# A change to a kernel

A Trainium2 kernel in raw Bass. Each change is traced through the code before it is run; then its result is given, and at the end why.

## The inputs

From the reference program:

~~~python
D_MODEL = 1024
BATCH = 1
SEQ = 512
DEPTH = 2
GRID_W = 64
CTX_LEN = 256
EPS = 1e-6
F32 = jnp.float32
A_HEADS = 4
A_HEAD_DIM = 64
A_WIDTH = A_HEADS * A_HEAD_DIM
A_CHUNK = 128
B_HEADS = 8
B_NOPE = 64
B_ROPE = 32
B_QK = B_NOPE + B_ROPE
B_V = 64
B_WIDTH = B_HEADS * B_V
B_Q_RANK = 256
B_KV_RANK = 128
B_QBLOCK = 128
ROPE_THETA = 10000.0
C_HEADS = 4
C_DK = 64
C_DV = 64
C_KWIDTH = C_HEADS * C_DK
C_WIDTH = C_HEADS * C_DV
C_CHUNK = 64
D_MIX = A_WIDTH + B_WIDTH + C_WIDTH
IN_SPLITS = (A_WIDTH, A_WIDTH, B_Q_RANK, B_KV_RANK, B_ROPE, C_KWIDTH, C_KWIDTH, C_KWIDTH, C_WIDTH, C_WIDTH)
D_IN = sum(IN_SPLITS)
SPLIT_IDX = tuple(sum(IN_SPLITS[:i + 1]) for i in range(len(IN_SPLITS) - 1))
P_HEADS = 8
P_KEY_DIM = 256
P_N_KEYS = 128
P_N_EXPERTS = P_N_KEYS * P_N_KEYS
P_TOPK = 16
P_TOKEN_BLOCK = 128
kernel_name = 'hybrid_dit_gmlp_mla_hgrn2_peer'
_drawn_inputs = setup_inputs
def setup_inputs(seed: int = 0) -> dict:
    key = jax.random.key(seed)
    ks = jax.random.split(key, 26)
    def nrm(k, shape, scale=1.0):
        return jax.random.normal(k, shape, dtype=F32) * scale
    def gain(k, shape):
        return 1.0 + 0.02 * jax.random.normal(k, shape, dtype=F32)
    return {
        'x': nrm(ks[0], (BATCH, SEQ, D_MODEL)),
        'c': nrm(ks[1], (BATCH, D_MODEL)),
        'ctx': nrm(ks[2], (BATCH, CTX_LEN, D_MODEL)),
        'c_ctx': nrm(ks[3], (D_MODEL,)),
        'ln1_w': gain(ks[4], (DEPTH, D_MODEL)),
        'ln2_w': gain(ks[5], (DEPTH, D_MODEL)),
        'w_mod': nrm(ks[6], (DEPTH, D_MODEL, 6 * D_MODEL), 0.5 * D_MODEL ** -0.5),
        'b_mod': nrm(ks[7], (DEPTH, 6 * D_MODEL), 0.02),
        'w_in': nrm(ks[8], (DEPTH, D_MODEL, D_IN), D_MODEL ** -0.5),
        'w_out': nrm(ks[9], (DEPTH, D_MIX, D_MODEL), D_MIX ** -0.5),
        'a_norm_w': gain(ks[10], (DEPTH, A_WIDTH)),
        'a_w_s': nrm(ks[11], (DEPTH, A_HEADS, A_CHUNK, A_CHUNK), A_CHUNK ** -0.5),
        'a_b_s': gain(ks[12], (DEPTH, A_HEADS, A_CHUNK)),
        'b_q_norm_w': gain(ks[13], (DEPTH, B_Q_RANK)),
        'b_w_uq': nrm(ks[14], (DEPTH, B_Q_RANK, B_HEADS * B_QK), B_Q_RANK ** -0.5),
        'b_kv_norm_w': gain(ks[15], (DEPTH, B_KV_RANK)),
        'b_w_ukv': nrm(ks[16], (DEPTH, B_KV_RANK, B_HEADS * (B_NOPE + B_V)), B_KV_RANK ** -0.5),
        'b_q_head_norm_w': gain(ks[17], (DEPTH, B_QK)),
        'b_k_head_norm_w': gain(ks[18], (DEPTH, B_QK)),
        'c_lb_logits': nrm(ks[19], (DEPTH, 2, C_KWIDTH)),
        'c_out_norm_w': gain(ks[20], (DEPTH, C_DV)),
        'p_w_q': nrm(ks[21], (DEPTH, D_MODEL, P_HEADS * P_KEY_DIM), D_MODEL ** -0.5),
        'p_sub_keys': nrm(ks[22], (DEPTH, P_HEADS, 2, P_N_KEYS, P_KEY_DIM // 2), (P_KEY_DIM // 2) ** -0.5),
        'p_u': nrm(ks[23], (DEPTH, P_N_EXPERTS, D_MODEL), D_MODEL ** -0.5),
        'p_v': nrm(ks[24], (DEPTH, P_N_EXPERTS, D_MODEL), 1.0),
    }
def setup_inputs(seed=0):
    import zlib
    import numpy as np
    out = dict(_drawn_inputs(seed))
    spreads = {}
    factors = {'a_norm_w': 2.968,
     'a_b_s': 3.076,
     'b_q_norm_w': 7.634,
     'b_kv_norm_w': 4.848,
     'b_q_head_norm_w': 7.867,
     'b_k_head_norm_w': 6.51,
     'c_out_norm_w': 3.658}
    for name, (base, spread) in spreads.items():
        noise = np.random.default_rng([zlib.crc32(name.encode()), seed]).standard_normal(out[name].shape)
        drawn = base * np.exp(spread * noise) if base else spread * noise
        out[name] = __import__('jax').numpy.asarray(drawn.astype(out[name].dtype))
    for name, factor in factors.items():
        out[name] = (out[name] * factor).astype(out[name].dtype)
    return out
~~~

## The kernel

This version passes the check below. Parts that the changes do not touch are left out, as marked.

~~~python
from collections import defaultdict
from contextlib import ExitStack
import numpy as np
import concourse.bass as bass
from concourse import mybir
P = 128
DEPTH = 2
D = 1024
KD = D // P
NCTX, NLAT = 256, 512
T = NCTX + NLAT
NTT = T // P
# ... lines 13 to 28 left out
MOD_TILES = 6 * KD
MOD_FIRST = 2 * KD
MOD_LATER = DEPTH * MOD_TILES - MOD_FIRST
MOD_FRONT, MOD_OWN = 8, 32
MOD_NEXT = MOD_LATER - MOD_FRONT - MOD_OWN
MOD_AFTER = (20, 7, 7, 6)
IN_TILES, OUT_TILES, WQ_TILES, EXPERT_TILES = 18, 8, 16, 256
LAYER_TILES = IN_TILES + OUT_TILES + WQ_TILES + EXPERT_TILES
# ... lines 37 to 42 stand in the diff
PT_SLOTS = 3
PT_PAIRS = (BH * 4, BH * 3)
NEGMAX = 52
RINGS = (5, 6)
GROUPS = TB // 4
PAR = {"ln1": 0, "ln2": 8, "bqn": 16, "bkvn": 18, "qhw": 19, "khw": 20, "qrw": 21, "krw": 22, "conorm": 23}
NPAR = 24
# ... lines 50 to 67 left out
def segs_of(layer, context_too):
    return (LAT, CTX) if context_too or layer < DEPTH - 1 else (LAT,)
# ... lines 70 to 75 left out
    def upto(self, sem, k=1):
        self.n[sem] += k
        return self.at(sem, self.n[sem])
# ... lines 79 to 88 left out
def build_program(nc, mod_pairs, mod_tiles, tiles, x_in, consts, params, bmod, cond, cond_rows, arow, aws, bw, keys, lblog, rope, expert_pairs, rows0, rows1, gates, out):
    sem_ctx = ExitStack()
    def semaphore(name):
        return sem_ctx.enter_context(nc.semaphore(name))
# ... lines 93 to 112 left out
    hi_done = semaphore("hi_done")
    lo_done = semaphore("lo_done")
    tile_passed = semaphore("tile_passed")
    psum_V_full = semaphore("psum_V_full")
# ... lines 117 to 123 stand in the diff
    cond_ready = semaphore("cond_ready")
    lb_exp = semaphore("lb_exp")
    mod_landed = [semaphore("mod_landed%d" % m) for m in range(MOD_SLOTS)]
    mod_passed = semaphore("mod_passed")
    mod_added = semaphore("mod_added")
    mod_ready = semaphore("mod_ready")
    sq_ready = semaphore("sq_ready")
# ... lines 131 to 178 left out
    cond_landed = semaphore("cond_landed")
    cond_rows_ready = semaphore("cond_rows_ready")
    mix_lo = semaphore("mix_lo")
    mix_ready = semaphore("mix_ready")
    x_ready = semaphore("x_ready")
# ... lines 184 to 197 left out
    def place(name, shape, dt=F32, offset=None):
        size = int(np.prod(shape[1:])) * 4
        if offset is None:
            offset = at[0]
            at[0] += (size + 31) // 32 * 32
        return nc.alloc_sbuf_tensor_at(name, shape, dt, offset=offset)
    xT = place("xT", [P, KD, T])
    raw = place("raw", [P, RAW, D])
    SH = at[0]
    split_hi = place("split_hi", [P, SPLIT, KD, P], F32R)
    split_lo = place("split_lo", [P, SPLIT, KD, P], F32R)
    HB = at[0]
    h_hi = place("h_hi", [P, KD, T], F32R)
    h_lo = place("h_lo", [P, KD, T], F32R)
    CW = consts.shape[1]
    cst = place("cst", [P, CW])
    mod = place("mod", [P, DEPTH * MOD_TILES, 2])
    modA = place("modA", [P, DEPTH, 2, KD, 2])
    par = place("par", [P, DEPTH, NPAR])
    bm = place("bm", [P, DEPTH * MOD_TILES])
    lb = place("lb", [P, 8, 4])
    c_raw = place("c_raw", [P, KD, 2])
    small = place("small", [P, 160])
    first_key = place("first_key", [P, 4, 2])
    ident2 = place("ident2", [P, HALF])
    RB = at[0]
    assert RB + 75520 <= nc.sbuf_usable_end, (RB + 75520, nc.sbuf_usable_end)
    def in_r(name, offset, shape, dt=F32):
        assert offset + int(np.prod(shape[1:])) * 4 <= nc.sbuf_usable_end - RB, name
        return place(name, shape, dt, RB + offset)
    o = [0]
    def const(w):
        o[0] += w
        return cst[:, o[0] - w:o[0]]
    ident, ones, bones, iota = const(P), const(P), const(P), const(P)
    iota16 = const(TOPK)
    masks = const(NLB * 64).rearrange("p (l t) -> p l t", l=NLB)
    resets = const(T + 1)
    assert o[0] == CW
    a_wsT = in_r("a_wsT", 71424, [P, 4, P])
    a_bias = in_r("a_bias", 73472, [P, 2, P])
    a_norm = in_r("a_norm", 74496, [P, 256])
    mod_w = in_r("mod_w", 0, [P, MOD_SLOTS, 2, KD, P])
    sq = in_r("sq", 0, [P, 2, T])
    root = in_r("root", 6144, [P, T])
    tmp = in_r("tmp", 9216, [P, 2, T])
    au = in_r("au", 0, [P, 2, T])
    av = in_r("av", 6144, [P, NTT, 256])
    bq = in_r("bq", 12288, [P, 2, T])
# ... lines 247 to 256 left out
    mixF = place("mixF", [P, KD, T], F32, HB)
    HL = HB + KD * T * 4
    av_sq = place("av_sq", [P, NTT, 256], F32, HL)
    vn = place("vn", [P, NTT, 256], F32, HL + 6144)
    cb = place("cb", [P, 4, T], F32, HB + 6144)
    states = place("states", [P, 4, NTT, P], F32, HL)
    khT = place("khT", [P, NTT, 4, P], F32, HL + 12288)
    lvls = (place("lvl0", [P, 2, NLB, P], F32, HL + 12288), place("lvl1", [P, 2, NLB, P], F32, SH),
            place("lvl2", [P, 2, NLB, P], F32, SH + 8192))
# ... lines 266 to 272 left out
    vt = place("vt", [P, NTT, BH // 2, 3 * BV], F32, SH)
    qn = in_r("qn", 52224, [P, 2, T])
    kn = in_r("kn", 58368, [P, 2, T])
    q_sq = place("q_sq", [P, T], F32, HL + 18432)
    k_sq = place("k_sq", [P, T], F32, HL + 21504)
    b_sq = in_r("b_sq", 39936, [P, 3, T])
    q_raw = place("q_raw", [P, T], F32, HL)
    q_rot = place("q_rot", [P, T], F32, HL + 3072)
    k_raw = place("k_raw", [P, T], F32, HL + 6144)
# ... lines 282 to 284 left out
    cond_r = place("cond_r", [P, 2, D], F32, SH + 18432)
    mod_prod = place("mod_prod", [P, D], F32, SH + 18432 + 8192)
    mod_sum = place("mod_sum", [P, MOD_OWN, 2], F32, SH + 18432 + 12288)
# ... lines 288 to 330 left out
    psV = nc.alloc_psum_tensor("psV", [P, 4, 512], F32)
# ... lines 332 to 359 left out
    def _(pe):
        seen = Counts()
# ... lines 362 to 379 left out
        def feature_tile(ring, segs, banks=2):
            w = next_tile()
            ps, full, free = (psA, psum_A_full, psum_A_free) if ring == "A" else (psV, psum_V_full, psum_V_free)
# ... lines 383 to 402 left out
        def sum_rows(segs, matrix, src, steps=1, rows=P):
            f = seen.bank(psum_A_free)
            pe.wait_ge(psum_A_free, seen.upto(psum_A_free, 2))
            for b, (s, n, _) in enumerate(segs):
                for k in range(steps):
                    ins = mm(psA[0:rows, f + b, 0:n], matrix, src(k)[:, s:s + n], k == 0, k == steps - 1,
                             last=k == steps - 1)
            ins.then_inc(psum_A_full, 2)
# ... lines 411 to 417 stand in the diff
                        ins = nc.tensor.matmul(psV[:, f, 4 * m + 2 * j:4 * m + 2 * j + 2], mod_w[:, m, j, c], c_raw[:, c],
                                               start=c == 0, stop=c == KD - 1)
            ins.then_inc(psum_V_full, 4)
        def norm(l, which):
            segs = segs_of(l, which == 0)
            f = seen.bank(psum_A_free)
            pe.wait_ge(psum_A_free, seen.upto(psum_A_free, 2))
            for k in range(KD):
# ... lines 426 to 433 left out
        def mod_tile(dst, slot):
            pe.wait_ge(raw_landed[slot], seen.upto(raw_landed[slot], 16))
            for c in range(KD):
                ins = nc.tensor.matmul(dst, raw[:, slot, c * P:(c + 1) * P], c_raw[:, c], start=c == 0, stop=c == KD - 1)
# ... lines 438 to 442 left out
                    feature_tile("A", both if t in (4, 5) or 8 <= t < 12 else own)
                else:
                    token_tile(own if t < 16 else both)
        def gated_mlp(l):
# ... lines 447 to 449 left out
            for hp in range(2):
                f = seen.bank(psum_V_free)
                pe.wait_ge(psum_V_free, seen.upto(psum_V_free, 2))
                for b, (s, n, _) in enumerate(segs):
                    for t in range(n // P):
                        tt = s // P + t
                        for hd in range(2):
                            h = 2 * hp + hd
                            ins = mm(psV[64 * hd:64 * hd + 64, f + b, t * P:(t + 1) * P], vn[:, tt, 64 * h:64 * h + 64],
                                     a_wsT[:, h], True, True, last=hd == 1)
                ins.then_inc(psum_V_full, 2)
        def hgrn(l):
# ... lines 462 to 479 left out
            for i in range(NTT - 1):
                f = seen.bank(psum_V_free)
                pe.wait_ge(psum_V_free, seen.upto(psum_V_free, 2))
# ... lines 483 to 491 left out
            def scores(u):
# ... lines 493 to 496 left out
                pe.wait_ge(psum_V_free, seen.upto(psum_V_free, 2))
# ... lines 498 to 509 left out
            def output(u, fo):
# ... lines 511 to 527 left out
                if end:
# ... lines 529 to 531 left out
                    pe.sem_inc(att_used, 1)
# ... lines 533 to 536 left out
            pe.wait_ge(psum_V_full, seen.n[psum_V_free])
            pe.sem_inc(unit_passed, 1)
# ... lines 539 to 548 left out
        def attention(l):
# ... lines 550 to 614 left out
            pe.wait_ge(psum_V_free, seen.n[psum_V_free] + 4)
# ... lines 616 to 675 left out
                feature_tile("V", segs_of(l, False))
        def route(l):
            segs = segs_of(l, False)
            pe.wait_ge(keys_landed, seen.upto(keys_landed, 16))
            def score(t):
                pe.wait_ge(q_ready, seen.upto(q_ready))
                f = seen.bank(psum_V_free)
                pe.wait_ge(psum_V_free, seen.upto(psum_V_free, 2))
# ... lines 684 to 689 left out
                feature_tile("A", segs)
# ... lines 691 to 702 left out
            if l == 0:
                f = seen.bank(psum_V_free)
                pe.wait_ge(psum_V_free, seen.upto(psum_V_free, 2))
# ... lines 706 to 722 left out
            if l == 0:
                modulate(MOD_NEXT - mod_done[0])
                pe.wait_ge(mod_passed, MOD_LATER)
                pe.sem_inc(psum_V_full, 2)
# ... lines 727 to 743 left out
        def experts(l):
# ... lines 745 to 770 left out
            def superblock(first=False, end=False):
# ... lines 772 to 782 left out
                apply_v(v0, 0, range(4, len(pieces)), first)
# ... lines 784 to 796 left out
            pe.wait_ge(psum_V_free, seen.n[psum_V_free] + 4)
            apply_u(next_tile())
            apply_u(next_tile())
            superblock(first=True)
# ... lines 801 to 811 left out
            for j, (_, count) in enumerate(GATHERED[l]):
                for k in range(KD):
                    y_ = y_token(j)[:, k]
                    c0 = k * count
                    o_ = y_bank(j, c0 // 512)[:, c0 % 512:c0 % 512 + count]
                    if count == P:
                        ins = nc.tensor.transpose(o_, y_, ident)
# ... lines 819 to 825 stand in the diff
        pe.sem_inc(psum_V_free, 4)
        pe.sem_inc(psum_A_free, 4)
        pe.sem_inc(gelu_ready, 2)
        modulation()
        for l in range(DEPTH):
# ... lines 831 to 841 left out
        pe.wait_ge(psum_V_full, seen.n[psum_V_free])
    @block.sync
    def _(sp):
        seen = Counts()
        def load(n, where=None):
            if n >= RAW:
                sp.wait_ge(hi_done, seen.at(hi_done, n - RAW + 1))
                sp.wait_ge(lo_done, seen.at(lo_done, n - RAW + 1))
            sp.dma_start(raw[:, n % RAW, :], tiles[tile_row(n) if where is None else where])\
               .then_inc(raw_landed[n % RAW], 16)
        def load_many(n, end):
# ... lines 853 to 856 left out
            if rounds:
                with sp.Fori(0, rounds) as i:
# ... lines 859 to 864 left out
        def load_pair(n, where):
            sp.wait_ge(hi_done, seen.at(hi_done, n + 2 - RAW))
            sp.wait_ge(lo_done, seen.at(lo_done, n + 2 - RAW))
            sp.dma_start(raw[:, n % RAW:n % RAW + 2, :], expert_pairs[where]).then_inc(raw_landed[n % RAW], 16)
        def load_pairs(l, first, end):
            rounds = (end - first) // 2
            with sp.Fori(0, rounds) as i:
                seen.enter(i, {hi_done: 4, lo_done: 4})
                for b in range(2):
                    load_pair(EX0[l] + 2 * (first + b), i * 2 + (l * EXPERT_TILES // 2 + first + b))
            seen.leave(rounds)
            for p in range(first + 2 * rounds, end):
                load_pair(EX0[l] + 2 * p, l * EXPERT_TILES // 2 + p)
        def later_modulation(first, count, n0):
            slots = [(n0 + n) % RAW for n in range(RAW)]
            for n, b in enumerate(slots):
                sp.wait_ge(hi_done, n0 - RAW + n + 1)
                sp.wait_ge(lo_done, n0 - RAW + n + 1)
                sp.dma_start(raw[:, b, :], mod_tiles[first + n]).then_inc(raw_landed[b], 16)
            with sp.Fori(0, count // RAW - 1) as i:
                seen.enter(i, {mod_passed: RAW})
                for n, b in enumerate(slots):
                    sp.wait_ge(mod_passed, seen.upto(mod_passed))
                    sp.dma_start(raw[:, b, :], mod_tiles[i * RAW + (first + RAW + n)]).then_inc(raw_landed[b], 16)
            seen.leave(count // RAW - 1)
            for n, b in enumerate(slots):
                sp.wait_ge(mod_passed, seen.upto(mod_passed))
                if n0 < EX0[0]:
# ... lines 893 to 899 stand in the diff
            if l == 0:
                load_many(done, OUT0[l])
                later_modulation(0, MOD_FRONT + MOD_OWN, OUT0[l])
                load_many(OUT0[l] + RAW, EX0[l])
                later_modulation(MOD_FRONT + MOD_OWN, MOD_NEXT, EX0[l])
# ... lines 905 to 910 left out
            with sp.Fori(0, (tb1 - tb0) // 2) as i:
                seen.enter(i, {gates_full: 2})
                for b in range(2):
                    sp.wait_ge(gates_full, seen.upto(gates_full))
                    sp.dma_start(gates.rearrange("q p t n -> t p q n")[i * 2 + (tb0 + b)],
                                 g_buf[:, b].rearrange("p (q k) t -> p q (k t)", q=NQUAD)).then_inc(g_stored[b], 16)
            seen.leave((tb1 - tb0) // 2)
            load_pairs(l, 3, EXPERT_TILES // 2)
            done = EX0[l] + EXPERT_TILES
# ... lines 920 to 929 stand in the diff
            pool.dma_start(a_norm[:], arow[l, :, 256:512]).then_inc(aw_landed, 16)
        a_weights(0)
        for b in range(2):
            seen.n[g_stored[b]] = 16
        for l in range(DEPTH):
# ... lines 935 to 939 left out
            if l == 0:
                pool.dma_start(cond_r[:], cond_rows).then_inc(cond_landed, 16)
# ... lines 942 to 994 left out
            pool.wait_ge(x_ready, 3 + 2 * l)
            if l + 1 < DEPTH:
                a_weights(l + 1)
        pool.dma_start(out, xT[:, :, NCTX:T]).then_inc(out_stored, 16)
        pool.wait_ge(out_stored, 16)
    @block.scalar
    def _(act):
        seen = Counts()
        seen.n[psum_A_free] = 4
        A = nc.scalar.activation
# ... lines 1005 to 1015 left out
        def pair(f):
            return psA[:, f:f + 2, :].rearrange("p b n -> p (b n)")
        def norm(l, which):
            segs = segs_of(l, which == 0)
            t0 = segs[-1][0]
            for k in range(KD):
                if k >= 2:
                    act.wait_ge(sq_used, seen.upto(sq_used))
                A(sq[:, k % 2, t0:T], xT[:, k, t0:T], ACT.Square).then_inc(sq_ready, 1)
# ... lines 1025 to 1040 left out
        def copy_pair(f, segs, fn, dst, rows=slice(0, P), src_rows=None, **kw):
# ... lines 1042 to 1045 left out
        def in_projection(l):
            own = segs_of(l, False)
            both = segs_of(l, True)
            for t in range(IN_TILES):
# ... lines 1050 to 1068 left out
                else:
                    dst = (av, ci)[(t - 14) // 2]
# ... lines 1071 to 1077 left out
            act.sem_inc(proj_ready, 1)
# ... lines 1079 to 1087 left out
        def hgrn(l):
# ... lines 1089 to 1100 left out
            act.sem_inc(khT_ready, 1)
# ... lines 1102 to 1117 left out
        def attention(l):
# ... lines 1119 to 1148 left out
            def project_k(h):
# ... lines 1150 to 1156 left out
                act.sem_inc(headsq, 1)
# ... lines 1158 to 1187 left out
            def exponent(n):
# ... lines 1189 to 1196 left out
                act.sem_inc(pt_ready, 1)
            def max_row(h):
# ... lines 1199 to 1204 left out
                act.sem_inc(max_ready, 1)
            def take_out(h):
# ... lines 1207 to 1211 left out
                for b, (s, n, _) in enumerate(own):
                    A(sums[r, s:s + n], psV[others, b, 0:n], ACT.Copy)
                    ins = A(mixF[r, 2 + h // 2, s:s + n], psV[r, b, 0:n], ACT.Copy)
# ... lines 1215 to 1219 left out
            for tt in range(NTT):
# ... lines 1221 to 1223 left out
                    ins = A(vt[:, tt, :, 2 * BV * odd:2 * BV * odd + BV],
                            psA[:, f, :].rearrange("p (a b c) -> p a b c", b=2, c=BV)[:, :, odd], ACT.Copy)
                ins.then_inc(psum_A_free, 1)
# ... lines 1227 to 1235 stand in the diff
                    exponent(NLAT)
                    if h:
                        take_out(h - 1)
# ... lines 1239 to 1255 left out
            if l == 0:
                for b in range(RAW):
                    seen.n[raw_landed[b]] += 16 * (MOD_FRONT + MOD_OWN) // RAW
# ... lines 1259 to 1264 left out
        def route(l):
            segs = segs_of(l, False)
            for t in range(WQ_TILES):
# ... lines 1268 to 1272 left out
                act.sem_inc(q_ready, 1)
# ... lines 1274 to 1278 left out
            act.sem_inc(htok_ready, 1)
            for tt in route_order(l):
# ... lines 1281 to 1290 left out
                act.sem_inc(sel_copied, 1)
# ... lines 1292 to 1295 left out
        def build_gates(l):
            tb0, tb1 = gate_blocks(l)
            with act.Fori(0, (tb1 - tb0) // 2) as i:
                seen.enter(i, {psum_A_full: 2 * GROUPS, psum_A_free: 2 * GROUPS, g_stored[0]: 16, g_stored[1]: 16})
                for b in range(2):
# ... lines 1301 to 1308 left out
                    act.sem_inc(gates_full, 1)
# ... lines 1310 to 1356 left out
                    weigh(spread[3 + c])
            assert unit[0] == UNITS[l]
            split_to(min(EX0[l] + EXPERT_TILES + 2, N_TILES))
        for b in range(2):
# ... lines 1361 to 1369 stand in the diff
        T0 = [0]
# ... lines 1371 to 1376 stand in the diff
            hgrn(l)
            attention(l)
            mix_split()
            for t in range(OUT_TILES):
                split_to(OUT0[l] + t + 3)
            act.wait_ge(x_ready, seen.upto(x_ready))
# ... lines 1383 to 1387 left out
    def _(dve):
        seen = Counts()
        seen.n[psum_V_free] = 4
        V = nc.vector
        splits = [0]
        def split_one():
# ... lines 1394 to 1400 left out
            V.tensor_tensor(split_lo[:, n % SPLIT].rearrange("p k n -> p (k n)"), raw[:, n % RAW, :],
                            split_hi[:, n % SPLIT].rearrange("p k n -> p (k n)").bitcast(F32), ALU.subtract).then_inc(lo_done, 1)
# ... lines 1403 to 1406 left out
        def norm(l, which):
# ... lines 1408 to 1410 left out
            def lo(k):
                dve.wait_ge(hhi_ready, seen.upto(hhi_ready))
                for s, n, j in segs:
                    shift = mod[:, l * 48 + which * 24 + k, j:j + 1]
# ... lines 1415 to 1427 left out
        def gated_mlp(l):
            t0 = 0 if l < DEPTH - 1 else NCTX // P
            dve.wait_ge(av_squared, seen.upto(av_squared))
            V.tensor_reduce(small[:, 4 * t0:24], av_sq[:, t0:].rearrange("p t (h c) -> p (t h) c", c=64), AX.X, ALU.add).then_inc(a_sums, 1)
# ... lines 1432 to 1434 left out
            V.tensor_tensor(v4, av[:, t0:].rearrange("p t (h c) -> p (t h) c", c=64),
                                     small[:, 24 + 4 * t0:48].unsqueeze(2).broadcast_to([P, 24 - 4 * t0, 64]), ALU.mult).then_inc(dve_chain, 1)
            dve.wait_ge(dve_chain, seen.upto(dve_chain))
            dve.wait_ge(aw_landed, seen.upto(aw_landed, 48))
            V.tensor_tensor(vn[:, t0:], vn[:, t0:], a_norm[:].unsqueeze(1).broadcast_to([P, NTT - t0, 256]), ALU.mult).then_inc(vn_ready, 1)
            dve.wait_ge(vn_ready, seen.upto(vn_ready))
            segs = segs_of(l, False)
            for hp in range(2):
# ... lines 1443 to 1448 left out
                ins.then_inc(psum_V_free, 2)
                dve.wait_ge(psum_V_free, seen.upto(psum_V_free, 2))
# ... lines 1451 to 1453 left out
            dve.sem_inc(a_done, 1)
        def hgrn(l):
# ... lines 1456 to 1483 left out
            V.tensor_tensor(kk_sum[:], kk[:, 0:2], kk[:, 2:4], ALU.add).then_inc(dve_chain, 1)
# ... lines 1485 to 1499 left out
            for i in range(NTT - 1):
# ... lines 1501 to 1511 left out
                ins.then_inc(psum_V_free, 2)
                dve.wait_ge(psum_V_free, seen.upto(psum_V_free, 2))
            dve.sem_inc(state_ready, 1)
# ... lines 1515 to 1542 left out
            def scores(u):
                f = seen.bank(psum_V_full)
                dve.wait_ge(psum_V_full, seen.upto(psum_V_full, 2))
                V.tensor_tensor(attm[:], psV[:, f:f + 2, 0:448].rearrange("p h (l t) -> p h l t", l=NLB),
                                masks.unsqueeze(1).broadcast_to([P, 2, NLB, 64]), ALU.mult).then_inc(dve_chain, 1)
# ... lines 1548 to 1550 left out
                V.tensor_copy(att[:, u % 2, 1], psV[:, f:f + 2, 448:512]).then_inc(psum_V_free, 2)
                V.tensor_reduce(att[:, u % 2, 0], attm[:].rearrange("p h l t -> p h t l"), AX.X, ALU.add).then_inc(att_ready, 1)
                dve.wait_ge(psum_V_free, seen.upto(psum_V_free, 2))
                dve.wait_ge(att_ready, seen.upto(att_ready))
            groups = [0]
            def collect(u):
# ... lines 1557 to 1566 left out
                V.tensor_tensor(o_, o_, psA[:, f + 1, 0:n], ALU.add).then_inc(psum_A_free, 2)
# ... lines 1568 to 1570 left out
            if l == 0:
                dve.wait_ge(mod_passed, MOD_FRONT)
                n = slice(MOD_FIRST, MOD_FIRST + MOD_FRONT)
                V.tensor_tensor(mod[:, n, :], psA[:, front_bank[0], 0:2 * MOD_FRONT].rearrange("p (n j) -> p n j", j=2),
                                bm[:, n].unsqueeze(2).broadcast_to([P, MOD_FRONT, 2]), ALU.add).then_inc(mod_added, 1)
# ... lines 1576 to 1589 left out
            dve.sem_inc(units_done, 1)
        def attention(l):
# ... lines 1592 to 1613 left out
            V.tensor_tensor(krx[R, 0], krx[R, 0], krx[R, 1], ALU.add).then_inc(dve_chain, 1)
            dve.wait_ge(dve_chain, seen.upto(dve_chain))
            N = slice(0, 64)
            def project(h, part):
# ... lines 1618 to 1624 left out
                else:
# ... lines 1626 to 1628 left out
                    V.tensor_tensor(q_raw[R, t0:T], q_raw[R, t0:T], q_rot[R, t0:T], ALU.add).then_inc(dve_chain, 1)
# ... lines 1630 to 1632 left out
                    dve.sem_inc(head_ready, 1)
            def row_max(b, q):
                c = NEGMAX + 4 * b + q
                dve.wait_ge(scores_ready, seen.upto(scores_ready))
                if b == 0:
                    src, dst = psV[:, 2:4, :].rearrange("p b n -> p (b n)")[:, 0:T], small[:, c:c + 1]
                else:
                    src, dst = psV[:, 2:4, 0:NCTX], small[:, c:c + 2]
                V.tensor_reduce(dst, src, AX.X, ALU.max, negate=True).then_inc(negmax_ready, 1)
# ... lines 1642 to 1649 left out
            mods = [0]
            def modulate(h):
                if l or h < 0:
                    return
                i = mods[0]
                mods[0] += 1
# ... lines 1656 to 1662 stand in the diff
                dve.wait_ge(mod_passed, MOD_FRONT + i + 1)
            if l == 0:
                for b in range(RAW):
                    seen.n[raw_landed[b]] += 16 * MOD_FRONT // RAW
# ... lines 1667 to 1696 left out
            if l == 0:
                n = slice(MOD_FIRST + MOD_FRONT, MOD_FIRST + MOD_FRONT + MOD_OWN)
                V.tensor_tensor(mod[:, n, :], mod_sum[:], bm[:, n].unsqueeze(2).broadcast_to([P, MOD_OWN, 2]),
                                ALU.add).then_inc(dve_chain, 1)
                dve.wait_ge(dve_chain, seen.upto(dve_chain))
        def mix_split(l):
            t0 = segs_of(l, False)[-1][0]
            for k in range(KD):
                V.tensor_copy(mix_r[:, k % 2, t0:T], mixF[:, k, t0:T]).then_inc(dve_chain, 1)
                dve.wait_ge(dve_chain, seen.upto(dve_chain))
                V.tensor_tensor(h_lo[:, k, t0:T], mixF[:, k, t0:T], mix_r[:, k % 2, t0:T].bitcast(F32), ALU.subtract).then_inc(mix_lo, 1)
                dve.wait_ge(mix_lo, seen.upto(mix_lo))
        def add_gated(l, part, k, f, segs, banks=2):
# ... lines 1710 to 1712 left out
            ins.then_inc(psum_V_free, banks)
            dve.wait_ge(psum_V_free, seen.upto(psum_V_free, banks))
        def x_signal():
            dve.sem_inc(x_ready, 1)
        def route(l):
            segs = segs_of(l, False)
            tts = [(b, tt, tt - s // P) for b, (s, n, _) in enumerate(segs) for tt in range(s // P, (s + n) // P)]
            for t in range(WQ_TILES):
# ... lines 1721 to 1732 left out
                ins.then_inc(psum_V_free, 2)
                dve.wait_ge(psum_V_free, seen.upto(psum_V_free, 2))
# ... lines 1735 to 1745 left out
            for tt in route_order(l):
# ... lines 1747 to 1790 left out
                V.tensor_tensor(best[:], best[:], small[:, 128:136].unsqueeze(2).broadcast_to([P, PH, TOPK]), ALU.subtract).then_inc(cand_raw, 1)
                dve.wait_ge(cand_raw, seen.upto(cand_raw))
                for two in range(2):
                    V.tensor_tensor(eq[:], ab_f[:, two].unsqueeze(2).broadcast_to([P, P, TOPK]),
                                             iota16.unsqueeze(1).broadcast_to([P, P, TOPK]), ALU.is_equal).then_inc(dve_chain, 1)
                    dve.wait_ge(dve_chain, seen.upto(dve_chain))
                    e4 = eq[:].rearrange("p (h k) a -> p h k a", h=PH)
                    V.tensor_tensor(e4, e4, sit[:, :, two, :].unsqueeze(2).broadcast_to([P, PH, TOPK, TOPK]), ALU.mult).then_inc(dve_chain, 1)
                    dve.wait_ge(dve_chain, seen.upto(dve_chain))
                    V.tensor_tensor(eq_sum[:, :, 0:8], eq[:, :, 0:8], eq[:, :, 8:16], ALU.add).then_inc(dve_chain, 1)
                    dve.wait_ge(dve_chain, seen.upto(dve_chain))
                    V.tensor_tensor(eq_sum[:, :, 8:12], eq_sum[:, :, 0:4], eq_sum[:, :, 4:8], ALU.add).then_inc(dve_chain, 1)
                    dve.wait_ge(dve_chain, seen.upto(dve_chain))
                    V.tensor_tensor(eq_sum[:, :, 12:14], eq_sum[:, :, 8:10], eq_sum[:, :, 10:12], ALU.add).then_inc(dve_chain, 1)
                    dve.wait_ge(dve_chain, seen.upto(dve_chain))
                    V.tensor_tensor(sel[:, two], eq_sum[:, :, 12], eq_sum[:, :, 13], ALU.add).then_inc(dve_chain, 1)
                    dve.wait_ge(dve_chain, seen.upto(dve_chain))
                dve.wait_ge(cand_exp, seen.upto(cand_exp))
                V.tensor_reduce(small[:, 136:144], best[:], AX.X, ALU.add).then_inc(dve_chain, 1)
# ... lines 1810 to 1829 left out
                V.tensor_tensor(sel[:, 2].rearrange("p (h k) -> p h k", h=PH), best[:],
                                small[:, 136:144].unsqueeze(2).broadcast_to([P, PH, TOPK]), ALU.mult).then_inc(sel_ready, 1)
                dve.wait_ge(sel_ready, seen.upto(sel_ready))
            if l == 0:
# ... lines 1834 to 1836 left out
                V.tensor_tensor(mod[:, n, :], psV[:, f, 0:2 * MOD_NEXT].rearrange("p (n j) -> p n j", j=2),
                                bm[:, n].unsqueeze(2).broadcast_to([P, MOD_NEXT, 2]), ALU.add).then_inc(psum_V_free, 2)
                dve.wait_ge(psum_V_free, seen.upto(psum_V_free, 2))
# ... lines 1840 to 1858 left out
        def experts(l):
# ... lines 1860 to 1868 left out
            def low(c, s):
                dve.wait_ge(whi_ready, seen.upto(whi_ready))
                V.tensor_tensor(W_lo[l][:, c], gel[l][:, c], W_hi[l][:, c].bitcast(F32),
                                ALU.subtract).then_inc(w_ready, 1)
# ... lines 1873 to 1875 left out
            def dot(u):
# ... lines 1877 to 1880 left out
                V.tensor_tensor_reduce(row, row, h_token(j), 1.0, 0.0, ALU.mult, ALU.add, pick_w[:, u:u + 1]).then_inc(dot_done, 1)
            def accumulate(u):
                j, first = pick(l, u)
# ... lines 1884 to 1932 left out
            dve.sem_inc(y_ready, 1)
# ... lines 1934 to 1939 left out
            for j, (t0, count) in enumerate(GATHERED[l]):
                dve.wait_ge(y_full, seen.upto(y_full))
                which = 0 if t0 >= NCTX else 1
                for k in range(KD):
                    c0 = k * count
                    ins = V.scalar_tensor_tensor(xT[:, k, t0:t0 + count], y_bank(j, c0 // 512)[:, c0 % 512:c0 % 512 + count],
                                                 mod[:, l * 48 + 40 + k, which:which + 1], xT[:, k, t0:t0 + count],
# ... lines 1947 to 1961 stand in the diff
            scale = mod[:, l * MOD_TILES + w * 24 + 8:l * MOD_TILES + w * 24 + 16, :]
            V.scalar_tensor_tensor(modA[:, l, w], scale, 1.0,
# ... lines 1964 to 1975 stand in the diff
        V.reciprocal(lb[:, 2, :], lb[:, 2, :]).then_inc(dve_chain, 1)
        dve.wait_ge(dve_chain, seen.upto(dve_chain))
# ... lines 1978 to 1984 stand in the diff
            for t in range(IN_TILES):
                split_to(min(IN0[l] + t + 3, OUT0[l]))
            dve.wait_ge(proj_ready, seen.upto(proj_ready))
# ... lines 1988 to 1997 left out
            x_signal()
# ... lines 1999 to 2003 left out
            x_signal()
def shape_constants():
# ... lines 2006 to 2009 left out
    iota = np.broadcast_to(p[None, :], (P, P))
    iota16 = np.broadcast_to(np.arange(TOPK)[None, :], (P, TOPK))
# ... lines 2012 to 2017 left out
    resets = np.broadcast_to((np.arange(T + 1) % P != 0)[None, :], (P, T + 1))
# ... lines 2019 to 2030 left out
    return np.ascontiguousarray(np.concatenate(parts, axis=1).astype(f32)), rope.reshape(BR, 4, T).astype(f32)
# ... lines 2032 to 2034 left out
def columns(v):
    return np.moveaxis(v.reshape(v.shape[:-1] + (-1, P)), -1, 0)
def kernel(x, c, ctx, c_ctx, ln1_w, ln2_w, w_mod, b_mod, w_in, w_out, a_norm_w, a_w_s, a_b_s,
# ... lines 2038 to 2041 left out
    A = np.asarray
    (x, c, ctx, c_ctx, ln1_w, ln2_w, w_mod, b_mod, w_in, w_out, a_norm_w, a_w_s, a_b_s, b_q_norm_w, b_w_uq,
     b_kv_norm_w, b_w_ukv, b_q_head_norm_w, b_k_head_norm_w, c_lb_logits, c_out_norm_w, p_w_q, p_sub_keys,
     p_u, p_v) = map(A, (x, c, ctx, c_ctx, ln1_w, ln2_w, w_mod, b_mod, w_in, w_out, a_norm_w, a_w_s, a_b_s,
# ... lines 2046 to 2050 left out
    kr_tile = np.concatenate([b_kr, b_kr, b_kr, b_kr[partner]])
    in_cols = np.concatenate([a_u, b_q, b_kv, kr_tile, c_q, c_f, c_b, c_g, a_v, c_i])
    tiles = np.empty((DEPTH * PLAIN_TILES, P, D), np.float32)
    expert_pairs = np.empty((DEPTH * EXPERT_TILES // 2, P, 2, D), np.float32)
# ... lines 2055 to 2059 left out
    for l in range(DEPTH):
# ... lines 2061 to 2063 left out
        u = p_u[l].reshape(NK, P, KD, P).transpose(0, 3, 2, 1).reshape(NK, P, D)
        v = p_v[l].reshape(NK, P, D)
        block = expert_pairs[l * EXPERT_TILES // 2:(l + 1) * EXPERT_TILES // 2]
        u2 = u.reshape(NSUPER, 2, P, D).transpose(0, 2, 1, 3)
        v2 = v.reshape(NSUPER, 2, P, D).transpose(0, 2, 1, 3)
        block[0] = u2[0]
        block[1:-1:2] = u2[1:]
        block[2:-1:2] = v2[:-1]
        block[-1] = v2[-1]
# ... lines 2073 to 2081 stand in the diff
    params = np.zeros((P, DEPTH, NPAR), np.float32)
    for l in range(DEPTH):
        params[:, l, 0:8] = columns(ln1_w[l])
        params[:, l, 8:16] = columns(ln2_w[l])
        params[:, l, 16:18] = columns(b_q_norm_w[l])
        params[:, l, 18:19] = columns(b_kv_norm_w[l])
        params[0:BQK, l, 19] = b_q_head_norm_w[l]
        params[0:BQK, l, 20] = b_k_head_norm_w[l]
        params[64:96, l, 21] = b_q_head_norm_w[l][64:][partner]
        params[64:96, l, 22] = b_k_head_norm_w[l][64:][partner]
        params[:, l, 23] = np.tile(c_out_norm_w[l], 2)
    bmod = columns(b_mod.reshape(-1))
    lblog = columns(c_lb_logits).reshape(P, DEPTH, 4)
    bias = np.repeat(a_b_s.reshape(DEPTH, 2, 2, 1, P), 64, axis=3).reshape(DEPTH, 2, P, P).transpose(0, 2, 1, 3)
    arow = np.concatenate([bias.reshape(DEPTH, P, 256), np.broadcast_to(a_norm_w[:, None, :], (DEPTH, P, 256))], axis=2)
    aws = a_w_s.transpose(0, 3, 1, 2)
    uq = b_w_uq.reshape(DEPTH, 2, P, BH, BQK).transpose(0, 2, 1, 3, 4)
    uq = np.concatenate([uq, uq[..., 64:][..., partner]], axis=-1)
    ukv = b_w_ukv.reshape(DEPTH, P, BH, BN + BV)
    bw = np.concatenate([uq.reshape(DEPTH, P, 2048),
                         ukv[..., :BN].reshape(DEPTH, P, 512), ukv[..., BN:].reshape(DEPTH, P, 512)], axis=2)
    keys = p_sub_keys.reshape(DEPTH, WQ_TILES, NK, P).transpose(0, 3, 1, 2)
    consts, rope = shape_constants()
    inputs = dict(mod_pairs=mod_pairs, mod_tiles=mod_tiles, tiles=tiles, x_in=x_in, consts=consts, rope=rope, params=params, bmod=bmod, cond=cond, cond_rows=cond_rows, arow=arow,
                  aws=aws, bw=bw, keys=keys, lblog=lblog, expert_pairs=expert_pairs,
                  rows0=np.concatenate([p_u[0], p_v[0]], axis=1), rows1=np.concatenate([p_u[1], p_v[1]], axis=1))
# ... lines 2108 to 2115 left out
    return y.transpose(1, 0, 2).reshape(1, D, NLAT).transpose(0, 2, 1)
~~~

## The check

Each version is built for the chip and then run in the instruction-level simulator with its race detector on. The run must end, and the outputs must be finite and agree with the reference within bounds. A version can fail by a data race, a semaphore race, a deadlock, NaN or inf, wrong values, a read of memory that it has not written, or a refusal by the build. The simulator fills memory that was never written with NaN and refuses most reads of bytes that still belong to an earlier tile.

## Change 1, to the kernel above

~~~diff
--- before.py
+++ after.py
@@ -37,6 +37,7 @@
 PLAIN_TILES = IN_TILES + OUT_TILES + WQ_TILES
 N_TILES = DEPTH * LAYER_TILES
 MOD_SLOTS = MOD_FIRST // 2
+PE_SLOTS = MOD_SLOTS // 2
 NSUPER = NK // 2
 NQUAD = NK // 4
 RAW, SPLIT = 4, 4
@@ -117,7 +118,8 @@
     psum_V_free = semaphore("psum_V_free")
     psum_A_full = semaphore("psum_A_full")
     psum_A_free = semaphore("psum_A_free")
-    inputs_landed = semaphore("inputs_landed")
+    x_landed = semaphore("x_landed")
+    small_landed = semaphore("small_landed")
     act_chain = semaphore("act_chain")
     pool_chain = semaphore("pool_chain")
     dve_chain = semaphore("dve_chain")
@@ -411,7 +413,7 @@
         def modulation():
             f = seen.bank(psum_V_free)
             pe.wait_ge(psum_V_free, seen.upto(psum_V_free, 4))
-            for m in range(MOD_SLOTS):
+            for m in range(PE_SLOTS):
                 pe.wait_ge(mod_landed[m], seen.upto(mod_landed[m], 16))
                 for j in range(2):
                     for c in range(KD):
@@ -819,7 +821,7 @@
                     else:
                         ins = mm(o_, y_, ident2[:], True, True, last=True)
                 ins.then_inc(y_full, 1)
-        pe.wait_ge(inputs_landed, seen.upto(inputs_landed, 16 * 13))
+        pe.wait_ge(small_landed, 16 * 5)
         pe.wait_ge(cond_ready, seen.upto(cond_ready))
         pe.sem_inc(oh_passed, 3)
         pe.sem_inc(acc_free, 1)
@@ -893,7 +895,7 @@
                     sp.dma_start(raw[:, b, :], tiles[tile_row(n0 + n)]).then_inc(raw_landed[b], 16)
                 elif n % 2:
                     sp.dma_start(raw[:, b - 1:b + 1, :], expert_pairs[n // 2]).then_inc(raw_landed[b - 1], 16)
-        for m in range(MOD_SLOTS):
+        for m in (m for pair in zip(range(PE_SLOTS), range(PE_SLOTS, MOD_SLOTS)) for m in pair):
             sp.dma_start(mod_w[:, m], mod_pairs[m]).then_inc(mod_landed[m], 16)
         done = 0
         for l in range(DEPTH):
@@ -920,10 +922,11 @@
     @block.gpsimd
     def _(pool):
         seen = Counts()
+        for dst, src in ((c_raw[:], cond), (cst[:], consts), (par[:], params), (bm[:], bmod), (lb[:, 0:2, :], lblog)):
+            pool.dma_start(dst, src).then_inc(small_landed, 16)
+        pool.dma_start(cond_r[:], cond_rows).then_inc(cond_landed, 16)
         for k in range(KD):
-            pool.dma_start(xT[:, k, :], x_in[:, k, :]).then_inc(inputs_landed, 16)
-        for dst, src in ((cst[:], consts), (par[:], params), (bm[:], bmod), (c_raw[:], cond), (lb[:, 0:2, :], lblog)):
-            pool.dma_start(dst, src).then_inc(inputs_landed, 16)
+            pool.dma_start(xT[:, k, :], x_in[:, k, :]).then_inc(x_landed, 16)
         def a_weights(l):
             pool.dma_start(a_wsT[:], aws[l]).then_inc(aw_landed, 16)
             pool.dma_start(a_bias[:], arow[l, :, 0:256]).then_inc(aw_landed, 16)
@@ -1227,9 +1230,9 @@
                 act.wait_ge(psum_A_free, seen.upto(psum_A_free, 1))
             act.sem_inc(v_ready, 1)
             if l == 0:
-                act.wait_ge(cond_landed, 16)
+                act.wait_ge(cond_landed, 32)
                 A(cond_r[:], cond_r[:], ACT.Silu).then_inc(cond_rows_ready, 1)
-                act.wait_ge(cond_rows_ready, 1)
+                act.wait_ge(cond_rows_ready, 2)
             for h in range(-1, BH):
                 now, after, later = h >= 0, h + 1 < BH, h + 2 < BH
                 if now:
@@ -1361,9 +1364,12 @@
             act.sem_inc(g_stored[b], 16)
             seen.n[g_stored[b]] = 16
         EPS_COL, EPS96_COL = small[:, 150:151], small[:, 151:152]
-        act.wait_ge(inputs_landed, seen.upto(inputs_landed, 16 * 13))
+        act.wait_ge(small_landed, 16 * 5)
         A(c_raw[:], c_raw[:], ACT.Silu).then_inc(cond_ready, 1)
         act.wait_ge(cond_ready, seen.upto(cond_ready))
+        act.wait_ge(cond_landed, 16)
+        A(cond_r[:], cond_r[:], ACT.Silu).then_inc(cond_rows_ready, 1)
+        act.wait_ge(cond_rows_ready, 1)
         act.wait_ge(mod_ready, seen.upto(mod_ready))
         A(lb[:, 3:5, :], lb[:, 3:5, :], ACT.Exp).then_inc(lb_exp, 1)
         act.wait_ge(lb_exp, seen.upto(lb_exp))
@@ -1371,6 +1377,7 @@
         for l in range(DEPTH):
             T0[0] = segs_of(l, False)[-1][0]
             act.wait_ge(x_ready, seen.upto(x_ready))
+            act.wait_ge(x_landed, 16 * KD)
             norm(l, 0)
             in_projection(l)
             gated_mlp(l)
@@ -1656,7 +1663,7 @@
                 slot = (OUT0[l] + MOD_FRONT + i) % RAW
                 w = raw[:, slot, :]
                 if i == 0:
-                    dve.wait_ge(cond_rows_ready, 1)
+                    dve.wait_ge(cond_rows_ready, 2)
                 dve.wait_ge(raw_landed[slot], seen.upto(raw_landed[slot], 16))
                 V.tensor_tensor_reduce(mod_prod[:], w, cond_r[:, 0], 1.0, 0.0, ALU.mult, ALU.add, mod_sum[:, i, 0:1])
                 V.tensor_tensor_reduce(w, w, cond_r[:, 1], 1.0, 0.0, ALU.mult, ALU.add, mod_sum[:, i, 1:2]).then_inc(mod_passed, 1)
@@ -1947,15 +1954,36 @@
                                                  ALU.mult, ALU.add)
             ins.then_inc(dve_chain, 1)
             dve.wait_ge(dve_chain, seen.upto(dve_chain))
-        dve.wait_ge(inputs_landed, seen.upto(inputs_landed, 16 * 13))
+        dve.sem_inc(x_ready, 1)
+        dve.wait_ge(small_landed, 16 * 5)
         V.memset(small[:, 150:151], EPS)
         V.tensor_tensor(ident2[:], ident[:, 0:HALF], ident[:, HALF:P], ALU.add)
         V.memset(small[:, 151:152], BQK * EPS).then_inc(dve_chain, 1)
         dve.wait_ge(dve_chain, seen.upto(dve_chain))
+        V.tensor_tensor(lb[:, 2, :], lb[:, 0, :], lb[:, 1, :], ALU.max).then_inc(dve_chain, 1)
+        dve.wait_ge(dve_chain, seen.upto(dve_chain))
+        V.tensor_tensor(lb[:, 3, :], lb[:, 0, :], lb[:, 2, :], ALU.subtract)
+        V.tensor_tensor(lb[:, 4, :], lb[:, 1, :], lb[:, 2, :], ALU.subtract).then_inc(dve_chain, 1)
+        dve.wait_ge(dve_chain, seen.upto(dve_chain))
+        dve.sem_inc(mod_ready, 1)
+        dve.wait_ge(cond_rows_ready, 1)
+        for m in range(PE_SLOTS, MOD_SLOTS):
+            dve.wait_ge(mod_landed[m], 16)
+            for i in range(2):
+                k = 2 * (m - PE_SLOTS) + i
+                w = mod_w[:, m, i].rearrange("p k n -> p (k n)")
+                V.tensor_tensor_reduce(mod_prod[:], w, cond_r[:, 0], 1.0, 0.0, ALU.mult, ALU.add, mod_sum[:, k, 0:1])
+                V.tensor_tensor_reduce(w, w, cond_r[:, 1], 1.0, 0.0, ALU.mult, ALU.add,
+                                       mod_sum[:, k, 1:2]).then_inc(dve_chain, 1)
+                dve.wait_ge(dve_chain, seen.upto(dve_chain))
+        n = 2 * PE_SLOTS
+        V.tensor_tensor(mod[:, n:MOD_FIRST, :], mod_sum[:, 0:MOD_FIRST - n],
+                        bm[:, n:MOD_FIRST].unsqueeze(2).broadcast_to([P, MOD_FIRST - n, 2]), ALU.add).then_inc(dve_chain, 1)
+        dve.wait_ge(dve_chain, seen.upto(dve_chain))
         f = seen.bank(psum_V_full)
         dve.wait_ge(psum_V_full, seen.upto(psum_V_full, 4))
-        V.tensor_tensor(mod[:, 0:MOD_FIRST, :], psV[:, f, 0:2 * MOD_FIRST].rearrange("p (n j) -> p n j", j=2),
-                        bm[:, 0:MOD_FIRST].unsqueeze(2).broadcast_to([P, MOD_FIRST, 2]), ALU.add).then_inc(psum_V_free, 4)
+        V.tensor_tensor(mod[:, 0:n, :], psV[:, f, 0:2 * n].rearrange("p (n j) -> p n j", j=2),
+                        bm[:, 0:n].unsqueeze(2).broadcast_to([P, n, 2]), ALU.add).then_inc(psum_V_free, 4)
         dve.wait_ge(psum_V_free, seen.upto(psum_V_free, 4))
         def norm_scales(l, w):
             name = ("ln1", "ln2")[w]
@@ -1964,12 +1992,6 @@
                                    par[:, l, PAR[name]:PAR[name] + 8].unsqueeze(2).broadcast_to([P, KD, 2]),
                                    ALU.add, ALU.mult).then_inc(dve_chain, 1)
             dve.wait_ge(dve_chain, seen.upto(dve_chain))
-        V.tensor_tensor(lb[:, 2, :], lb[:, 0, :], lb[:, 1, :], ALU.max).then_inc(dve_chain, 1)
-        dve.wait_ge(dve_chain, seen.upto(dve_chain))
-        V.tensor_tensor(lb[:, 3, :], lb[:, 0, :], lb[:, 2, :], ALU.subtract)
-        V.tensor_tensor(lb[:, 4, :], lb[:, 1, :], lb[:, 2, :], ALU.subtract).then_inc(dve_chain, 1)
-        dve.wait_ge(dve_chain, seen.upto(dve_chain))
-        dve.sem_inc(mod_ready, 1)
         dve.wait_ge(lb_exp, seen.upto(lb_exp))
         V.tensor_tensor(lb[:, 2, :], lb[:, 3, :], lb[:, 4, :], ALU.add).then_inc(dve_chain, 1)
         dve.wait_ge(dve_chain, seen.upto(dve_chain))
@@ -1978,7 +2000,7 @@
         V.tensor_tensor(lb[:, 5, :], lb[:, 4, :], lb[:, 2, :], ALU.mult)
         V.tensor_tensor(lb[:, 6, :], lb[:, 3, :], lb[:, 2, :], ALU.mult).then_inc(dve_chain, 1)
         dve.wait_ge(dve_chain, seen.upto(dve_chain))
-        x_signal()
+        dve.wait_ge(x_landed, 16 * KD)
         for l in range(DEPTH):
             norm_scales(l, 0)
             norm(l, 0)
@@ -2073,9 +2095,11 @@
     assert at == DEPTH * PLAIN_TILES
     mods = np.concatenate([tiles_of(w_mod[l]) for l in range(DEPTH)])
     mod_tiles = mods[MOD_FIRST:]
-    turned = np.concatenate([w_mod[l].T.reshape(MOD_TILES, P, D) for l in range(DEPTH)])[MOD_FIRST:]
-    mod_tiles[MOD_FRONT:MOD_FRONT + MOD_OWN] = turned[MOD_FRONT:MOD_FRONT + MOD_OWN]
-    mod_pairs = mods[:MOD_FIRST].reshape(MOD_FIRST // 2, 2, P, KD, P).transpose(0, 2, 1, 3, 4)
+    turned = np.concatenate([w_mod[l].T.reshape(MOD_TILES, P, D) for l in range(DEPTH)])
+    mod_pairs = mods[:MOD_FIRST].reshape(MOD_FIRST // 2, 2, P, KD, P).transpose(0, 2, 1, 3, 4).copy()
+    first = MOD_FIRST + MOD_FRONT
+    mod_tiles[MOD_FRONT:MOD_FRONT + MOD_OWN] = turned[first:first + MOD_OWN]
+    mod_pairs[PE_SLOTS:] = turned[2 * PE_SLOTS:MOD_FIRST].reshape(PE_SLOTS, 2, P, KD, P).transpose(0, 2, 1, 3, 4)
     x_in = np.concatenate([ctx[0].T, x[0].T], axis=1).reshape(KD, P, T).transpose(1, 0, 2)
     cond = np.stack([c[0].reshape(KD, P).T, c_ctx.reshape(KD, P).T], axis=2)
     cond_rows = np.broadcast_to(np.stack([c[0], c_ctx.reshape(D)])[None], (P, 2, D))
~~~

### Trace

1. Hunks in the diff's order.
 - `PE_SLOTS = MOD_SLOTS // 2`. `MOD_FIRST = 2 * KD` is 16, so `MOD_SLOTS` is 8 and `PE_SLOTS` is 4.
 - `inputs_landed` becomes `x_landed` and `small_landed`.
 - PE `modulation()` runs 4 slots instead of 8, into bank `f` of `psV`.
 - PE waits `small_landed` at 80 instead of `inputs_landed` at 208.
 - SP loads `mod_w` slots in the order 0, 4, 1, 5, 2, 6, 3, 7.
 - Pool loads five small tensors, then `cond_r`, then eight pieces of `xT`.
 - ACT's later `cond_landed` and `cond_rows_ready` waits go to 32 and 2.
 - ACT's preamble waits `small_landed` and gains a Silu on `cond_r`.
 - ACT waits `x_landed` at 128 before `norm(l, 0)`.
 - DVE's later `cond_rows_ready` wait becomes 2.
 - DVE's preamble: `x_ready` is signalled first, the `lb` work moves up, slots 4 to 7 are reduced on DVE, and the old `x_signal()` becomes a wait on `x_landed`.
 - Host: slots 4 to 7 of `mod_pairs` hold transposed rows.

2. Small inputs. Pool issues five DMAs, each `.then_inc(small_landed, 16)`, for a total of 80. The waits are `16 * 5`, the full total, so no partial sum can meet them. `x_landed` gets 8 increments of 16, and the waits ask `16 * KD` = 128. Both close on full counts.

3. PE's share. m runs 0 to 3 and j 0 to 1, and columns `4 * m + 2 * j` run 0, 2, ..., 14, each two wide. DVE reads `psV[:, f, 0:2 * n]` with n = 8, which is columns 0 to 15. The increment of 4 on `psum_V_full` meets the wait of 4. The shapes agree.

4. DVE's share. m = 4 gives k = 0, 1; m = 5 gives 2, 3; m = 7 gives 6, 7. `mod_sum[:, 0:8]` is then added to `bm[:, 8:16]` and stored in `mod[:, 8:16]`. On the host, `turned[8:16]` reshaped to `(4, 2, P, KD, P)` and transposed leaves each partition one feature with its 1024 inputs in order, matching `cond_r[:, 0]`. The `.copy()` keeps `mod_pairs` apart from `mods`, and `turned[24:56]` goes to `mod_tiles[8:40]` as before. The values are right. Each second product increments `dve_chain` and is awaited before `mod_sum` is read.

5. Do `cond_r`, `mod_prod` and `mod_sum` collide with the split buffers? `split_hi` takes SH to SH+16384 and `split_lo` SH+16384 to SH+32768. The three lie at SH+18432, SH+26624 and SH+30720, all inside `split_lo`. Its printed writer is DVE's `split_one`, which comes after the preamble on the same engine, and the last preamble uses are awaited. That collision is closed by the `dve_chain` waits.

6. Second load of `cond_r`. Pool issues it under `if l == 0`, after lines 935 to 939, which are left out. Its ordering against the first Silu and DVE's reads cannot be read there. The counts 16 then 32, and 1 then 2, fit two loads and two Silus.

7. Deadlock? DVE increments `mod_ready` before it waits `cond_rows_ready`. ACT does Silu on `c_raw`, then on `cond_r`, and only then waits `mod_ready`. ACT's `lb_exp` increment comes before DVE's wait for it. PE needs `cond_ready` and `mod_landed`. No cycle appears.

8. What did the moved `x_ready` signal protect? In the old preamble `x_signal()` stood after DVE's `psum_V_full` wait of 4, so ACT's first `x_ready` pass implied that PE had finished reading `mod_w`. Now `dve.sem_inc(x_ready, 1)` is DVE's first preamble act and implies nothing. The new ACT wait covers `xT` only.

9. Does ACT's `norm(0, 0)` write where `mod_w` lives? `mod_w = in_r("mod_w", 0, [P, MOD_SLOTS, 2, KD, P])` begins at RB+0, with 2·8·128·4 = 8192 bytes per slot. `sq = in_r("sq", 0, [P, 2, T])` also begins at RB+0, with 3072 bytes per half. So `sq[:, 0]` covers bytes 0 to 3071 and `sq[:, 1]` bytes 3072 to 6143, both inside `mod_w` slot 0. Slot 0 is still one that PE reads in `modulation()`.

10. Which waits lie ahead of that write? ACT's list, all printed, is: `small_landed` 80, `cond_ready` (its own), `cond_landed` 16, `cond_rows_ready` (its own), `mod_ready` (DVE, given after `small_landed`), `lb_exp` (its own), `x_ready` 1 (DVE's first act) and `x_landed` 128. None comes from PE, none is a `mod_landed`, and none is a DVE signal placed after `psum_V_full`. In the loop, k = 0 and k = 1 skip `if k >= 2: act.wait_ge(sq_used, ...)`. The first `A(sq[:, k % 2, t0:T], ...)` therefore runs with nothing ordering it against SP's DMA into `mod_w[:, 0]` or PE's matmuls on `mod_w[:, 0, j, c]`. The Trainium skill's architecture page says the engines run in parallel and synchronise only through semaphores.

11. Can another path supply the order? From k = 2, `sq_used` holds ACT, but two squares have already been written. `x_landed` comes from Pool's DMAs, and the skill's DMA page states that nothing orders DMAs across the 16 engines, so SP's earlier issue does not help either. The suspicion stands: a write-write pair with the slot 0 load and a write-read pair with PE's modulation.

12. Other reuses of that region: DVE writes slots 4 to 7 (bytes 32768 to 65535) in place, each after its own `mod_landed`. ACT's k ≥ 2 squares rewrite the same two halves of `sq` and follow PE's norm, which comes after `modulation()` in PE order. These add nothing earlier.

13. Forecast. The arithmetic, counts and layout hold and no hang shows. The early `x_ready` drops the only printed edge between the use of `mod_w` slot 0 and the first two squares into `sq`. That pair is unordered on every schedule, so the race detector should report it; damaged modulation values would be a later symptom.

Verdict before the run: it fails with a data race (chance of passing: 4 in 100).

### Result

The version failed with a data race.

~~~text
RaceCondition: Single-core race (core 0)
WRITE(sq_69) without proper synchronization with prior op READ(mod_w_68) which is PE instruction #1, but this WRITE is only synchronized with PE instructions through #0.
Prior Instruction I-164 :  PE Matmult wait:S[mod_landed0]>=16 out=[dt.float32@psV_set:[[2048, 128], [1, 2]]] in=[dt.float32@c_raw_61_set:[[16, 128], [1, 2]], dt.float32@mod_w_68_set:[[16384, 128], [1, 128]]] start_tensor_calc=True stop_tensor_calc=False tile_size=(128, 128) tile_position=(0, 0) 
Current Instruction I-11923 : ACT Activation wait:S[x_landed]>=128 out=[dt.float32@sq_69_set:[[1536, 128], [1, 768]]] in=[dt.float32@xT_49_set:[[6144, 128], [1, 768]], 0, 1, 0] func=ActivationFunctionType.Square  update:S[sq_ready]++1
~~~

## Trying a fix

Steps 8 to 10 found this. The write to `sq_69` is ACT's Square I-11923, waiting `x_landed` >= 128; the read of `mod_w_68` is PE's Matmult I-164, PE instruction #1. The moved `x_ready` signal must again follow DVE's `psum_V_full` wait, which also covers slots 4 to 7.

~~~diff
--- before.py
+++ after.py
@@ -1955,5 +1955,4 @@
             ins.then_inc(dve_chain, 1)
             dve.wait_ge(dve_chain, seen.upto(dve_chain))
-        dve.sem_inc(x_ready, 1)
         dve.wait_ge(small_landed, 16 * 5)
         V.memset(small[:, 150:151], EPS)
@@ -1986,4 +1985,5 @@
                         bm[:, 0:n].unsqueeze(2).broadcast_to([P, n, 2]), ALU.add).then_inc(psum_V_free, 4)
         dve.wait_ge(psum_V_free, seen.upto(psum_V_free, 4))
+        x_signal()
         def norm_scales(l, w):
             name = ("ln1", "ln2")[w]
~~~

ACT's first square now follows PE's last modulation matmul and DVE's in-place products. The number of `x_ready` increments is unchanged. No cycle arises: ACT gives `cond_ready`, `cond_rows_ready` and `lb_exp` before it waits `x_ready`, and PE's modulation needs no square. The main risk left is the second `cond_r` load, whose order rests on left-out Pool lines and which the first race could have hidden; that order is likely present. Chance of passing: 84 in 100.

The patched version passed the check.

The run confirms that the restored order ends the reported race; no race shows in the second `cond_r` load, where the forecast guessed at left-out lines. The patched version was not run on a chip. In "`psum_V_full` wait, which also covers slots 4 to 7", the wait covers PE's slots 0 to 3; DVE's own `dve_chain` waits cover 4 to 7. "Must" is too strong: a PE signal to ACT would also do. The patch cures the fault and gives up the squares' overlap with modulation.

## Why change 1 failed

The deciding rule is the one that the Trainium skill's architecture page gives: engines synchronise only through semaphores. Two tensors placed over the same bytes and used by different engines therefore need a semaphore path from the last use of one to the first write of the other.

In the passing kernel DVE gave both `mod_ready` and `x_signal()` after `dve.wait_ge(psum_V_full, ...)`, and ACT waited on both, so either one protected these lines. Change 1 moved both ahead of that wait. On a chip, a square could overwrite weights before PE reads them, or the weights could land over squares (not run).

The trace in hindsight. The forecast of a data race was right. Steps 9 and 10 decided it: shared bytes at offset 0, then a list of ACT's waits that holds nothing from PE.

Step 13 is false in "drops the only printed edge": the old `dve.sem_inc(mod_ready, 1)` also stood after the `psum_V_full` wait, and ACT waits on it, so two edges were lost. Step 10 lists the moved `mod_ready` correctly.

The other numbers recount: 80, 128, `turned[24:56]`, 8192 bytes per slot, and slots 4 to 7 at 32768 to 65535.

Step 6 left an order to left-out lines, and step 12 rested on the unseen givers of `sq_used`. The first pair of step 11, the write-write pair with the slot 0 load, is not named by the message. The patched version orders that pair too, since PE waits `mod_landed` before the matmuls that DVE's signal now follows. One restored edge was enough: `mod_ready` stays early.

To carry over. When a change moves a signal earlier in an engine's program, list every wait it used to imply for the receiver and look for another path that still implies it. Where none does, compare the byte ranges of the receiver's next accesses with buffers that other engines or DMAs may still be reading or writing.
